# A change to a kernel

A Trainium2 kernel in raw Bass. Each change is traced through the code before it is run; then its result is given, and at the end why.

## The inputs

From the reference program:

~~~python
D_MODEL = 1024
BATCH = 1
SEQ = 256
DEPTH = 2
D_FF = 2816
NORM_EPS = 1e-6
LRU_WIDTH = 512
LRU_HEADS = 8
LRU_HEAD_DIM = LRU_WIDTH // LRU_HEADS
LRU_CONV_WIDTH = 4
LRU_C = 8.0
MLA_HEADS = 8
QK_NOPE_DIM = 64
QK_ROPE_DIM = 32
V_HEAD_DIM = 64
Q_LORA_RANK = 384
KV_LORA_RANK = 256
ROPE_THETA = 10000.0
Q_BLOCK = 128
CONV_CH = 512
CONV_WIDTH = 31
N_BRANCH = 3
IN_A = 2 * LRU_WIDTH
IN_B = Q_LORA_RANK + KV_LORA_RANK + QK_ROPE_DIM
IN_C = 2 * CONV_CH
IN_G = N_BRANCH * D_MODEL
D_IN = IN_A + IN_B + IN_C + IN_G
MAX_POS_OFFSET = 4096
HEAD_DIM = 64
FOX_HEADS = 4
NSA_HEADS = 8
NSA_KV_GROUPS = 2
DIL_HEADS = 4
MIX_WIDTH = (FOX_HEADS + NSA_HEADS + DIL_HEADS) * HEAD_DIM
DIL_PATTERNS = ((128, 1), (512, 4), (2048, 16))
ROPE_THETA_2 = 500000.0
ROPE_DIM = HEAD_DIM // 4
CMP_BLOCK = 32
CMP_STRIDE = 16
CMP_HIDDEN = 4 * HEAD_DIM
SEL_BLOCK = 64
SEL_TOPK = 16
NSA_WINDOW = 512
CONV_WIDTH_2 = 3
RMS_EPS = 1e-6
NEG_INF = -1e30
FORCE_SCORE = 1e9
N_IN = sum(IN_SPLITS)
def setup_inputs(seed=0):
    out = dict(first_inputs(seed))
    for name, value in second_inputs(seed + 1).items():
        if name != "x":
            out[name + "_2"] = value
    return out
def setup_inputs(seed=0):
    import zlib
    import numpy as np
    out = dict(_drawn_inputs(seed))
    spreads = {}
    factors = {'ffn1_norm': 3.328,
     'lru_b_gate': 32.303,
     'q_norm': 8.0,
     'kv_norm': 5.043,
     'conv_ln_g': 2.842,
     'ffn2_norm': 3.959,
     'b_nsa_gate_2': 8.0,
     'cmp_pos_k_2': 4.987,
     'conv_b_2': 4.937,
     'conv_ln_b': 5.925,
     'conv_b_out': 3.657}
    for name, (base, spread) in spreads.items():
        noise = np.random.default_rng([zlib.crc32(name.encode()), seed]).standard_normal(out[name].shape)
        drawn = base * np.exp(spread * noise) if base else spread * noise
        out[name] = __import__('jax').numpy.asarray(drawn.astype(out[name].dtype))
    for name, factor in factors.items():
        out[name] = (out[name] * factor).astype(out[name].dtype)
    return out
~~~

## The kernel

This version passes the check below. Parts that the changes do not touch are left out, as marked.

~~~python
import concourse.bass as bass
from concourse import mybir
from contextlib import ExitStack
import numpy as np
F32 = mybir.dt.float32
F32R = mybir.dt.float32r
I32 = mybir.dt.int32
ACT = mybir.ActivationFunctionType
ALU = mybir.AluOpType
AX = mybir.AxisListType
T = 256
P = 128
D = 1024
KT = D // P
DEPTH = 2
# ... lines 16 to 22 left out
FFN_AHEAD = 4
# ... lines 24 to 56 left out
CONST, NCONST = columns([("ones", P), ("ident", P), ("causal", 384), ("freq1", 1), ("phase1", 1), ("eps", 1), ("tiny", 1),
# ... lines 58 to 85 left out
FREER = dict(pb="a", pc="v", pa="a", stat_lat="a", uq="v", uk="a", uv="a", lr="a", li="a", S="v", T="a", V="v",
             A="v", C="a", B="v", O="v", stat_mu="v", stat_ln="a", stat="a", up="v", down="v") | {("pa", 0): "v", ("pa", 1): "v"}
FIXED_BANK = dict(stat_lat=7, stat_mu=7, stat_ln=7, stat=7, T=6, V=7)
class Groups:
    def __init__(self, steps, freer=FREER, fixed=FIXED_BANK):
        self.mark, self.bank, self.freer = {}, {}, {}
        marks = 0
# ... lines 93 to 98 stand in the diff
                continue
            if kind.startswith("up"):
                main, bank = i % 4, i % 4
            elif kind.startswith("down"):
                bank = 2 + i % 2
                main = 3
            elif kind == "S":
                bank = 4 + i % 2
            elif kind == "cmp":
# ... lines 108 to 124 left out
        self.marks, self.last = marks, last
class Signal:
    def __init__(self, sem, per, ahead=0):
        self.sem, self.per, self.ahead = sem, per, ahead
# ... lines 129 to 136 left out
    last = {("lr", 0): ("li", 1), ("uq", 0): ("uq", 1), ("uq", 2): ("uq", 3), ("uk", 0): ("uv", 1)}
# ... lines 138 to 142 left out
FOX_HEADS, NSA_HEADS, DIL_HEADS, HD = 4, 8, 4, 64
GROUPS = 2
ATTN_SCALE = HD ** -0.5
CMP_BLOCK, CMP_STRIDE = 32, 16
N_CMP = (T - CMP_BLOCK) // CMP_STRIDE + 1
SLOT = 16
# ... lines 149 to 151 left out
VB_COLS = 288
KC, VC, NQ, KS, KW, FQ, FK, DQ, DK, FGATE = 0, 1, 2, 6, 7, 8, 10, 12, 14, 16
F_TILES = [(2 * i, 2 * i + 1) for i in range(8)] + [(16,)]
ROTATED = {0: (KC,), 1: (2, 3), 2: (4, 5), 3: (KS, KW), 6: (12, 13), 7: (14, 15)}
HEADS2 = [(kind, i, e) for i in range(4) for e in range(2) for kind in ("sel", "win")] \
    + [(kind, i, e) for kind in ("fox", "dil") for i in range(2) for e in range(2)]
NSA_LAST = 16
LAST_OF_TILE = {n for n in range(16) if n % 4 == 3} | {n for n in range(16, 24) if n % 2}
# ... lines 160 to 185 stand in the diff
UNIT_ORDER2 = [g for g in STEPS2 if g[0] in ("f", "va", "vb", "ca", "cmp", "O")]
UNIT_BLOCKS2 = dict(f=16, va=16, vb=4 * VB_COLS // P, ca=16, cmp=16, O=16)
UNITS2 = [8 if u == ("f", 8) else UNIT_BLOCKS2[u[0]] for u in UNIT_ORDER2] + FFN_UNITS
FFN2_AT = len(UNIT_ORDER2)
UNIT_OF2 = {u: n for n, u in enumerate(UNIT_ORDER2)}
def layer_steps2():
    return (STEPS2[:2] + [("stat", 0)] + STEPS2[2:] + [("stat", 1)] + [("up0", j) for j in range(2)] + [("stat", 2)] + [("up0", j) for j in range(2, FT)]
            + [("down0", t) for t in range(KT)] + [("stat", 3)])
def used_marks2(mark):
    both = {("va", 0): ("va", 1), ("vb", 0): ("vb", 1)}
# ... lines 196 to 205 left out
LAYER2_AT = [DEPTH * len(UNITS1) + l * len(UNITS2) for l in range(DEPTH)]
def build(nc, io):
    with ExitStack() as ctx:
        def sbuf(name, shape, dt=F32, stack=ctx):
            return stack.enter_context(nc.sbuf_tensor(name, shape, dt))
# ... lines 211 to 218 left out
        scr = sbuf("scr", [P, KT, T])
# ... lines 220 to 227 left out
        ident = const[:, CONST["ident"]:CONST["ident"] + P]
# ... lines 229 to 276 left out
        with ExitStack() as phase:
# ... lines 278 to 282 left out
            h1 = sbuf("h1", [P, 4, 2 * SLOT], F32, phase)
            h_rep = sbuf("h_rep", [P, 2, 4, 2 * SLOT], F32, phase)
            k_cmp = sbuf("k_cmp", [P, 2 * SLOT], F32, phase)
            v_cmp = sbuf("v_cmp", [P, HD], F32, phase)
            v_own = sbuf("v_own", [P, NSA_HEADS, HD], F32, phase)
            h1_rows = v_own[:].rearrange("p (a h) d -> p a (h d)", a=2)
            p_cmp = sbuf("p_cmp", [P, 2 * NSA_HEADS, SLOT], F32, phase)
# ... lines 290 to 298 stand in the diff
            win_hi = sbuf("win_hi", [P, WIN], F32R, phase)
            win_lo = sbuf("win_lo", [P, WIN], F32R, phase)
            o2_hi = sbuf("o2_hi", [P, 8, T], F32R, phase)
            o2_lo = sbuf("o2_lo", [P, 8, T], F32R, phase)
            decay = sbuf("decay", [FOX_HEADS, 5, T], F32, phase)
        merged = scr
        banks = [ctx.enter_context(nc.psum_tensor(f"bank{b}", [P, 512], F32)) for b in range(8)]
# ... lines 306 to 315 left out
        class Work:
# ... lines 317 to 323 left out
            def done(self, layer, group, more=0):
                return self.done_sem(layer, self.g.mark[group] + more)
# ... lines 326 to 344 left out
            def freed_sem(self, group):
                return self.freed[self.g.freer[group][0]].sem
# ... lines 347 to 417 left out
        n2 = Norms("2", 4, 2)
# ... lines 419 to 423 left out
        rotated = signal("rotated", 6)
        win_cleared = signal("win_cleared", 1)
        win_copied = signal("win_copied", 1)
        win_made = signal("win_made", 1)
        win_hi_ready = signal("win_hi_ready", 1)
        win_split = signal("win_split", 1)
# ... lines 430 to 439 left out
        max2_ready = signal("max2_ready", len(HEADS2))
        exp2_ready = signal("exp2_ready", len(HEADS2))
        sums2_ready = signal("sums2_ready", len(HEADS2))
        probs2_ready = signal("probs2_ready", len(HEADS2))
# ... lines 444 to 452 left out
        def load_unit(sp, s, src, more=0):
# ... lines 454 to 456 left out
            sp.dma_start(raw[:, s % RAW_SLOTS, 0:n], src).then_inc(stream.raw_full[s % RAW_SLOTS].sem, 16)
        def split_hi(act, s, more=0, half=0):
# ... lines 459 to 463 left out
            act.activation(w_hi[:, s % SPLIT_SLOTS, 0:n], raw[:, s % RAW_SLOTS, 0:n], ACT.Copy).then_inc(stream.hi_ready.sem, 1)
        def split_lo(dve, s, more=0):
            n = stream.units[s] * P
            dve.wait_ge(stream.hi_ready.sem, more + (s + 1))
            dve.tensor_tensor(w_lo[:, s % SPLIT_SLOTS, 0:n], raw[:, s % RAW_SLOTS, 0:n],
                              w_hi[:, s % SPLIT_SLOTS, 0:n].bitcast(F32), ALU.subtract).then_inc(stream.lo_ready.sem, 1)
        def weights_ready(pe, s, more=0):
            pe.wait_ge(stream.lo_ready.sem, more + (s + 1))
        class Splitter:
            def __init__(self, one, units):
                self.one, self.next, self.units = one, 0, units
            def until(self, s):
                while self.next <= min(s, self.units - 1):
                    self.one(self.next)
                    self.next += 1
# ... lines 479 to 503 left out
        def by_tiles(pe, work, l, groups, tile_ready, tile_used=None, stat_after=None, stat=None):
# ... lines 505 to 525 left out
        def norm_pe(pe, work, nm, l, n, tokens=False):
            pe.wait_ge(*nm.sq_summed(l, KT * n + KT))
            pe.wait_ge(*work.bank_free(l, ("stat", n)))
# ... lines 529 to 531 left out
            pe.wait_ge(*nm.sq_ready(l, KT * n + KT))
# ... lines 533 to 538 left out
        def norm_act_root(act, work, nm, l, n, into, width=T):
            act.preload_act_table_set(LOG_EXP)
            act.wait_ge(*work.done(l, ("stat", n)))
            act.activation(into[:, 0:width], work.out(("stat", n))[:, 0:width], ACT.Ln, scale=1.0 / D, bias=eps_col)
            act.drain().then_inc(work.freed_sem(("stat", n)), 1)
            act.activation(into[:, 0:width], into[:, 0:width], ACT.Exp, scale=-0.5).then_inc(nm.std_ready.sem, 1)
# ... lines 545 to 548 left out
        def raw_high(act, nm, t, gain):
            act.activation(h_hi[:, t], x[:, t], ACT.Identity, scale=gain).then_inc(nm.h_hi_ready.sem, 1)
        def raw_low(dve, nm, l, m, t, gain):
            dve.wait_ge(*nm.h_hi_ready(l, t + (KT * m + 1)))
            dve.scalar_tensor_tensor(h_lo[:, t], x[:, t], gain, h_hi[:, t].bitcast(F32), ALU.mult,
                                     ALU.subtract).then_inc(nm.h_ready.sem, 1)
        def scale_x(pool, nm, l, std_at):
            pool.wait_ge(*nm.std_ready(l, std_at))
            for t in range(KT):
                pool.tensor_tensor(scr[:, t], x[:, t], rinv[:, 0:T], ALU.mult).then_inc(nm.x_scaled.sem, 1)
        def true_high(act, nm, l, gain, work, last_raw):
            for t in range(KT):
                act.wait_ge(*nm.x_scaled(l, t + 1))
                act.wait_ge(*(nm.raw_used(l, t + 1) if t < KT - 1 else work.done(l, last_raw)))
                act.activation(h_hi[:, t], scr[:, t], ACT.Identity, scale=gain(t)).then_inc(nm.true_hi_ready.sem, 1)
# ... lines 564 to 568 left out
        def square(act, nm, l, k, src, parity):
            act.wait_ge(*nm.sq_summed(l, k - 2))
            act.activation(sq[:, parity], src, ACT.Square).then_inc(nm.sq_ready.sem, 1)
# ... lines 572 to 583 left out
        def ffn_pe(pe, work, nm, l, w, at, n, m, hidden, raw_units):
            up, down = f"up{w}", f"down{w}"
# ... lines 586 to 633 left out
        def ffn_act(act, l, w, at, then, split):
            up, down, work = f"up{w}", f"down{w}", work1
# ... lines 636 to 663 left out
        def ffn_dve(dve, l, w, at, n, then, split):
            up, down, work = f"up{w}", f"down{w}", work1
# ... lines 666 to 708 left out
        def load_loop(sp, src, at, count, skip=0):
# ... lines 710 to 729 left out
        def softmax_dve_max(dve, work, l, g, scale, bias, probs, row, parity, signal_):
            dve.wait_ge(*work.done(l, g))
            dve.scalar_tensor_tensor(probs[:, parity, :], work.out(g)[:, 0:384], scale, bias, ALU.mult,
                                     ALU.add).then_inc(work.freed_sem(g), 1)
            dve.drain()
            dve.tensor_reduce(row[:, 8 * parity:8 * parity + 1], probs[:, parity, 0:P], AX.X, ALU.max, negate=True)
            dve.tensor_reduce(row[:, 8 * parity + 1:8 * parity + 2], probs[:, parity, P:384], AX.X, ALU.max,
                              negate=True).then_inc(signal_.sem, 1)
        def softmax_act_exp(act, probs, row, parity, ready, signal_):
            act.wait_ge(*ready)
            act.activation(probs[:, parity, 0:P], probs[:, parity, 0:P], ACT.Exp, bias=row[:, 8 * parity:8 * parity + 1],
                           accum_out=row[:, 8 * parity + 2:8 * parity + 3])
            act.activation(probs[:, parity, P:384], probs[:, parity, P:384], ACT.Exp,
                           bias=row[:, 8 * parity + 1:8 * parity + 2],
                           accum_out=row[:, 8 * parity + 3:8 * parity + 4]).then_inc(signal_.sem, 1)
        def due(i, heads):
            return ([i - 1] if i else []) + ([i] if i == heads - 1 else [])
        def softmax_dve_sums(dve, row, parity, ready, signal_, gates=None):
            dve.wait_ge(*ready)
            inv = row[:, 8 * parity + 4:8 * parity + 6]
            last = dve.reciprocal(inv, row[:, 8 * parity + 2:8 * parity + 4])
            if gates is not None:
                dve.drain()
                last = dve.tensor_tensor(inv, inv, gates, ALU.mult)
            last.then_inc(signal_.sem, 1)
        def softmax_act_norm(act, probs, row, parity, ready, signal_):
            act.wait_ge(*ready)
            act.activation(probs[:, parity, 0:P], probs[:, parity, 0:P], ACT.Identity,
                           scale=row[:, 8 * parity + 4:8 * parity + 5])
            act.activation(probs[:, parity, P:384], probs[:, parity, P:384], ACT.Identity,
                           scale=row[:, 8 * parity + 5:8 * parity + 6]).then_inc(signal_.sem, 1)
# ... lines 761 to 764 left out
        BRANCH_VEC = dict(A=0, C=16, B=8)
# ... lines 766 to 864 left out
        def mixer1_act(act, l, split):
            work, at1 = work1, LAYER1_AT[l] + MIX1_AT
            for kind, i in EVAC1:
# ... lines 868 to 877 left out
                if kind == "pb":
                    act.wait_ge(*work.done(l, g))
                    for half in range(2):
                        t, src = 2 * i + half, out[:, half * T:half * T + T]
# ... lines 882 to 908 left out
                elif kind == "pa":
# ... lines 910 to 913 left out
                    else:
                        act.wait_ge(*work.done(l, g))
                        act.activation(pad_r[:, i, LRU_TAPS - 1:], out[:, 0:T], ACT.Identity, bias=col("b_pa", i))
                        act.activation(gelu[:, i], out[:, T:2 * T], ACT.Gelu_apprx_tanh,
                                       bias=col("b_pa", 4 + i)).then_inc(work.freed_sem(g), 1)
# ... lines 919 to 931 left out
                elif kind in ("lr", "li"):
                    act.wait_ge(*work.done(l, g))
                    into, bias = (r_g, "lru_br") if kind == "lr" else (i_g, "lru_bi")
# ... lines 935 to 954 left out
                elif kind == "T":
                    act.wait_ge(*work.done(l, g))
                    if i >= 2:
                        act.wait_ge(*work.done(l, ("V", i // 2 - 1)))
                    act.activation(probs_t1[:, i % 2, :], out[:, 0:384], ACT.Copy).then_inc(work.freed_sem(g), 1)
                elif kind == "V":
                    act.wait_ge(*work.done(l, g))
                    act.activation(o1_hi[:, i], out[:, 0:T], ACT.Copy).then_inc(o_hi_ready.sem, 1)
                elif kind in ("A", "B", "C"):
                    n = "ABC".index(kind) * KT + i
                    act.wait_ge(*work.done(l, g))
                    if n >= 2:
                        act.wait_ge(*merge_step(l, n - 1))
                    last = act.activation(gate[:, i % 2], out[:, 0:T], ACT.Tanh, scale=0.5,
                                          bias=derived[:, BRANCH_VEC[kind] + i:BRANCH_VEC[kind] + i + 1])
                    if kind == "C":
                        act.activation(y_b[:, i % 2], out[:, T:2 * T], ACT.Identity,
                                       bias=col("b_pw", i)).then_inc(work.freed_sem(g), 1)
                        act.wait_ge(*merge_step(l, n + 1))
                        act.activation(m_hi[:, i], merged[:, i], ACT.Copy).then_inc(m_hi_ready.sem, 1)
# ... lines 975 to 977 left out
                elif kind == "stat_ln":
                    act.preload_act_table_set(LOG_EXP)
                    act.wait_ge(*work.done(l, g))
                    act.activation(std[:], out[:, 0:T], ACT.Ln, scale=1.0 / 512, bias=eps_col)
                    act.drain().then_inc(work.freed_sem(g), 1)
                    act.activation(std[:], std[:], ACT.Exp, scale=-0.5).then_inc(ln_std.sem, 1)
# ... lines 984 to 988 left out
                    act.activation(cv_hi[:], conv[:], ACT.Copy).then_inc(cv_hi_ready.sem, 1)
# ... lines 990 to 1027 left out
        def mixer1_dve(dve, l, split):
# ... lines 1029 to 1044 left out
            def low_merged(i):
                dve.wait_ge(*m_hi_ready(l, i + 1))
                dve.tensor_tensor(m_lo[:, i], merged[:, i], m_hi[:, i].bitcast(F32), ALU.subtract).then_inc(m_split.sem, 1)
# ... lines 1048 to 1050 left out
            for kind, i in EVAC1:
# ... lines 1052 to 1055 left out
                if kind == "pa":
# ... lines 1057 to 1070 left out
                    if i < RAW_UNITS1:
                        dve.wait_ge(*work.done(l, g))
                        dve.tensor_tensor(pad_r[:, i, LRU_TAPS - 1:], out[:, 0:T], rinv[:, 0:T], ALU.mult)
                        dve.tensor_tensor(gelu[:, i], out[:, T:2 * T], rinv[:, 0:T], ALU.mult).then_inc(work.freed_sem(g), 1)
# ... lines 1075 to 1086 left out
                elif kind == "pb" and i == 0:
                    dve.wait_ge(*xa_hi_ready(l, 1))
                    dve.tensor_tensor(xa_lo[:], xa[:], xa_hi[:].bitcast(F32), ALU.subtract).then_inc(xa_split.sem, 1)
                elif g == ("li", 1):
                    dve.wait_ge(*decay_ready(l, 1))
                    dve.tensor_tensor(r_g[:], ratio, r_g[:], ALU.subtract).then_inc(ratio_ready.sem, 1)
# ... lines 1093 to 1102 left out
                elif kind == "stat_lat":
# ... lines 1104 to 1111 left out
                    dve.tensor_tensor(lat_lo[:], lat[:], lat_hi[:].bitcast(F32), ALU.subtract).then_inc(lat_split.sem, 1)
                    dve.wait_ge(*ya_hi_ready(l, 1))
                    dve.tensor_tensor(ya_lo[:], xa[:], ya_hi[:].bitcast(F32), ALU.subtract).then_inc(ya_split.sem, 1)
                elif kind == "pc":
                    dve.wait_ge(*sig_ready(l, i + 1))
                    dve.scalar_tensor_tensor(glu[:, i, CONV_TAPS - 1:], out[:, 0:T], col("b_pc", i), gate[:, i % 2],
                                             ALU.add, ALU.mult).then_inc(work.freed_sem(g), 1)
# ... lines 1119 to 1124 left out
                elif kind == "uq":
# ... lines 1126 to 1132 left out
                    dve.tensor_tensor(b, view[96:128], trig1[96:128].unsqueeze(1).to_broadcast([32, 2, T]),
                                      ALU.mult).then_inc(work.freed_sem(g), 1)
# ... lines 1135 to 1139 left out
                elif kind == "S":
                    if i >= 2:
                        dve.wait_ge(*work.done(l, ("T", i - 2)))
# ... lines 1143 to 1145 left out
                elif kind == "V":
                    dve.wait_ge(*o_hi_ready(l, i + 1))
                    dve.tensor_tensor(o1_lo[:, i], out[:, 0:T], o1_hi[:, i].bitcast(F32), ALU.subtract).then_inc(work.freed_sem(g), 1)
                elif kind in ("A", "B", "C"):
                    if kind == "A":
                        convolve(TAPS_AT[kind])
                        dve.wait_ge(*gate_ready(l, i + 1))
                        dve.scalar_tensor_tensor(merged[:, i], gate[:, i % 2], 1.0, out[:, T:2 * T], ALU.add,
                                                 ALU.mult).then_inc(work.freed_sem(g), 1)
# ... lines 1155 to 1162 left out
                    else:
                        dve.wait_ge(*gate_ready(l, KT + i + 1))
                        dve.scalar_tensor_tensor(sq[:, i % 2], gate[:, i % 2], 1.0, out[:, T:2 * T], ALU.add,
                                                 ALU.mult).then_inc(work.freed_sem(g), 1)
                    dve.drain()
                    dve.tensor_tensor(merged[:, i], merged[:, i], sq[:, i % 2], ALU.add).then_inc(merge_step.sem, 1)
                    if kind == "B":
                        split.until(at1 + UNIT_OF[g] + AHEAD)
                        convolve(TAPS_AT[kind] if i < MU_AFTER - 1 else 4 * CONV_TAPS)
                        if i == KT - 1:
                            dve.wait_ge(*cv_hi_ready(l, 1))
                            dve.tensor_tensor(cv_lo[:], conv[:], cv_hi[:].bitcast(F32), ALU.subtract).then_inc(cv_split.sem, 1)
# ... lines 1175 to 1178 left out
                elif kind == "stat_mu":
                    dve.wait_ge(*work.done(l, g))
                    dve.tensor_scalar(std[:], out[:, 0:T], 1.0 / 512, None, ALU.mult).then_inc(work.freed_sem(g), 1)
                    dve.drain()
                    dve.tensor_tensor(conv[:], conv[:], std[:].unsqueeze(1).to_broadcast([P, 4, T]),
                                      ALU.subtract).then_inc(centred.sem, 1)
# ... lines 1185 to 1188 left out
                elif kind == "O":
                    dve.wait_ge(*work.done(l, g))
# ... lines 1191 to 1193 left out
                    dve.drain().then_inc(work.freed_sem(g), 1)
# ... lines 1195 to 1202 left out
        def c2(name, n=0, rows=slice(0, P), width=1):
            return const2[rows, CONST2[name] + n:CONST2[name] + n + width]
        def v2(name, n=0, rows=slice(0, P), width=1):
            return vec[rows, bass.ds(n + VEC2[name], width)]
        def head2(n):
            kind, i, e = HEADS2[n]
            rows = slice(64 * e, 64 * e + 64)
            if kind in ("sel", "win"):
                keys, at = (KS, 0) if kind == "sel" else (KW, GROUPS * HD)
                head = i + 4 * e
                values = [v2b[:, m, at + e * HD:at + (e + 1) * HD] for m in range(2)]
                return rows, NQ + i, keys, values, causal, gates2[:, :, 3 * head + (1 if kind == "sel" else 2)]
            head = 2 * i + e
            q, k, at, bias = (FQ, FK, 0, fox_bias[:, head]) if kind == "fox" else (DQ, DK, 256, c2("dil", width=384))
            return rows, q + i, k + i, [v2a[:, m, at + head * HD:at + (head + 1) * HD] for m in range(2)], bias, None
        qk_rot = sq[:].rearrange("p a t -> p (a t)")
        def mixer2_pe(pe, l):
            work, at2 = work2, LAYER2_AT[l]
            work.wait_banks_free(pe, l, [("f", 1), ("f", 2)])
            weights_ready(pe, at2 + 1)
            first_products(pe, n2, work, l, 0, [(("f", i + 1), at2 + i) for i in range(2)], lambda: None)
# ... lines 1224 to 1229 stand in the diff
                from_psum = {"R": [("f", i)], "SC": [("c2", 0)], "ct": [("cmp", 1)], "S": [("f", 5)] if i == 16 else [], "V": [("T", i)],
                             "W": [("T", i)], "J": [("TC", 0)]}.get(kind, [])
                work.wait_banks_free(pe, l, [("O", n) for n in range(4)] if g == ("K", 0) else [g] if opens else [], from_psum)
                if g == ("K", 0):
                    weights_ready(pe, at2 + UNIT_OF2["O", 3])
                if g in UNIT_OF2 and kind != "O":
                    s = at2 + UNIT_OF2[g]
                    weights_ready(pe, s)
                if kind == "f":
                    for half, t in enumerate(F_TILES[i]):
# ... lines 1240 to 1252 left out
                elif kind in ("ca", "cmp"):
                    pe.wait_ge(*win_split(l, 1))
# ... lines 1255 to 1271 left out
                elif kind == "SC":
                    pe.wait_ge(*rotated(l, 3))
# ... lines 1274 to 1282 left out
                elif kind == "cum":
                    pe.wait_ge(*decay_summed(l, 1))
                    for half in range(2):
                        last = pe.matmul(out[:, half * T:half * T + T], c2("pick", P * (2 * i + half), slice(0, FOX_HEADS), P),
                                         decay[:, 3], start=True, stop=True)
                elif kind == "S":
                    rows, q, k, _, _, _ = head2(i)
                    need = {0: 3, 20: 6}.get(i)
                    if need:
                        pe.wait_ge(*rotated(l, need))
                    out = work.out(g)
                    pe.matmul(out[:, 0:P], feat[rows, q, 0:P], feat[rows, k, 0:P], start=True, stop=True)
                    last = pe.matmul(out[:, P:3 * P], feat[rows, q, P:2 * P], feat[rows, k], start=True, stop=True)
# ... lines 1296 to 1302 stand in the diff
                    into = out[64 * e:64 * e + 64, 0:T]
                    more = what == "win"
                    pe.matmul(into, values[0], probs_t2[:, i % 2, 0:T], start=not more, stop=False, skip_group_check=more)
                    last = pe.matmul(into[:, P:T], values[1], probs_t2[:, i % 2, T:T + P], start=False, stop=True,
                                     skip_group_check=more)
                elif kind == "J":
# ... lines 1309 to 1311 left out
                elif kind in ("K", "O"):
                    if kind == "K" or i == 0:
                        pe.wait_ge(*o2_split(l, O_NEEDS[i if kind == "K" else KT - 1]))
# ... lines 1315 to 1325 left out
        def tile_of(n):
            kind, i, _ = HEADS2[n]
            return O2_TILE[kind] + i
        SPLIT_AT = {("J", 0): 1, ("J", 1): 2, ("W", 17): 3, ("W", 19): 4, ("W", 21): 5, ("W", 23): 6}
        def win_views(tile, par, e):
            v = feat[64 * e:64 * e + 64, tile].rearrange("p (n j a) -> p a j n", j=8, a=2)
            return v[:, par, :, 0:N_CMP], v[:, par, :, 1:N_CMP + 1]
        def mixer2_act(act, l, split):
            work, at2 = work2, LAYER2_AT[l]
# ... lines 1335 to 1361 stand in the diff
                    act.activation(v2b[:, i], out[:, 0:VB_COLS], ACT.Identity,
                                   scale=rinv[:, T + i:T + i + 1]).then_inc(work.freed_sem(g), 1)
                    if i == 1:
                        act.wait_ge(*gate_sums(l, 1))
                        act.activation(gates2[:], gates2[:], ACT.Sigmoid).then_inc(gates_ready.sem, 1)
                elif kind == "cmp":
                    act.activation(h1_rows[:, i], out[:, 0:2 * P], ACT.Gelu_apprx_tanh).then_inc(work.freed_sem(g), 1)
                elif kind == "ct":
                    act.activation(h1[:], out.rearrange("p (a c) -> p a c", a=4)[:, :, 0:2 * SLOT], ACT.Copy).then_inc(work.freed_sem(g), 1)
                elif kind == "c2":
                    act.activation(v_cmp[:], out[:, P:P + HD], ACT.Copy)
                    act.activation(k_cmp[0:64, 0:SLOT], out[0:64, 0:SLOT], ACT.Copy)
                    act.activation(k_cmp[64:P, SLOT:2 * SLOT], out[64:P, 0:SLOT], ACT.Copy).then_inc(work.freed_sem(g), 1)
                elif kind == "SC":
                    act.wait_ge(*cmp_shifted(l, 1))
                    act.activation(p_cmp[:], p_cmp[:], ACT.Exp).then_inc(cmp_exp.sem, 1)
# ... lines 1378 to 1386 stand in the diff
                    act.activation(probs_t2[:, i % 2, :], out[:, 0:384], ACT.Copy).then_inc(work.freed_sem(g), 1)
                elif kind == "W" and i < NSA_LAST:
                    act.activation(scr[:, HEADS2[i][1]], out[:, 0:T], ACT.Copy).then_inc(work.freed_sem(g), 1)
                elif kind == "W":
                    act.activation(o2_hi[:, tile_of(i)], out[:, 0:T], ACT.Copy).then_inc(o2_hi_ready.sem, 1)
                elif kind == "J":
                    act.wait_ge(*joined(l, i + 1))
# ... lines 1394 to 1403 stand in the diff
                dve.wait_ge(*forget_exp(l, 1))
                yield from log1p_steps(dve, decay[:, 2], decay[:, 4], decay[:, 1], decay[:, 3])
                dve.scalar_tensor_tensor(decay[:, 1], decay[:, 0], 0.0, decay[:, 4], ALU.min, ALU.subtract)
                dve.memset(decay[:, 2], 0.0)
# ... lines 1408 to 1410 left out
            forget = forget_steps()
            dve.memset(k_cmp[:], 0.0)
            dve.memset(win[:], 0.0).then_inc(win_cleared.sem, 1)
            dve.wait_ge(*n2.std_ready(l, 1))
# ... lines 1415 to 1424 stand in the diff
                if kind == "R":
                    tiles = ROTATED[i]
                    n, width = len(tiles), len(tiles) * T
                    part = feat[:, tiles[0]:tiles[0] + n]
# ... lines 1429 to 1431 left out
                    dve.wait_ge(*work.done(l, g))
                    dve.tensor_tensor(rot, out[:, 0:width].rearrange("p (a t) -> p a t", t=T), wide(sin2), ALU.mult).then_inc(work.freed_sem(g), 1)
                    dve.tensor_tensor(part, part, wide(cos2), ALU.mult)
                    dve.drain()
                    dve.tensor_tensor(part, part, rot, ALU.add).then_inc(rotated.sem, 1)
                elif g == ("f", 8):
                    dve.wait_ge(*work.done(l, g))
                    dve.tensor_tensor(decay[:, 0], out[0:FOX_HEADS, 0:T], rinv[0:FOX_HEADS, 0:T],
                                      ALU.mult).then_inc(work.freed_sem(g), 1)
                    dve.drain()
                    dve.tensor_scalar(decay[:, 0], decay[:, 0], v2("b_forget", rows=slice(0, FOX_HEADS)), None, ALU.add)
                    dve.drain()
# ... lines 1444 to 1457 stand in the diff
                    dve.tensor_tensor(gates2[:], v2b[:, :, 256:280], bias, ALU.add).then_inc(gate_sums.sem, 1)
                elif kind == "ct":
                    dve.wait_ge(*work.taken(l, g))
                    for t in range(2):
                        last = dve.tensor_copy(h_rep[:, t], h1[:, 2 + t].unsqueeze(1).to_broadcast([P, 4, 2 * SLOT]))
                    last.then_inc(rep_ready.sem, 1)
                elif kind == "c2":
                    dve.wait_ge(*work.taken(l, g))
                    dve.tensor_tensor(v_own[:], v_cmp[:].unsqueeze(1).to_broadcast([P, NSA_HEADS, HD]),
                                      c2("own", width=NSA_HEADS).unsqueeze(2).to_broadcast([P, NSA_HEADS, HD]),
                                      ALU.mult).then_inc(own_ready.sem, 1)
                elif kind == "SC":
                    dve.wait_ge(*work.done(l, g))
                    per_q = lambda ap, q: ap[:, 8 * q:8 * q + 8]
                    mask = lambda name, q: c2(name, SLOT * q, width=SLOT).unsqueeze(1).to_broadcast([P, NSA_HEADS, SLOT])
                    src = out[:, 0:2 * NSA_HEADS * SLOT].rearrange("p (h n) -> p h n", n=SLOT)
# ... lines 1474 to 1476 left out
                    last.then_inc(work.freed_sem(g), 1)
# ... lines 1478 to 1480 left out
                    dve.tensor_tensor(p_cmp[:], p_cmp[:], spread(0), ALU.subtract).then_inc(cmp_shifted.sem, 1)
# ... lines 1482 to 1498 left out
                elif kind == "cum":
                    dve.wait_ge(*work.done(l, g))
                    for half in range(2):
                        h = 2 * i + half
                        c = out[:, half * T:half * T + T]
                        dve.tensor_tensor(fox_bias[:, h, 0:P], causal[:, 0:P], c[:, 0:P], ALU.subtract)
                        last = dve.tensor_tensor(fox_bias[:, h, P:384], causal[:, P:384], c, ALU.subtract)
# ... lines 1506 to 1526 stand in the diff
                    dve.wait_ge(*work.done(l, g))
                    dve.tensor_tensor(pair, pair, halves(out[:, :]), ALU.add).then_inc(work.freed_sem(g), 1)
                    dve.drain().then_inc(joined.sem, 1)
                    dve.wait_ge(*o2_hi_ready(l, SPLIT_AT[g]))
                    dve.tensor_tensor(o2_lo[:, 2 + 2 * i:4 + 2 * i], pair, o2_hi[:, 2 + 2 * i:4 + 2 * i].bitcast(F32),
                                      ALU.subtract).then_inc(o2_split.sem, 1)
        def post_norm_dve(dve, l, n, m):
            dve.wait_ge(*n2.std_ready(l, n + 1))
            pair = lambda ap, t: ap[:, t:t + 2]
            for t in range(0, KT + 2, 2):
                if t < KT:
                    dve.tensor_tensor(pair(scr, t), pair(scr, t), std[:].unsqueeze(1).to_broadcast([P, 2, T]), ALU.mult)
                if t:
                    dve.tensor_tensor(pair(x, t - 2), pair(x, t - 2), pair(scr, t - 2), ALU.add).then_inc(x_new.sem, 2)
# ... lines 1541 to 1548 left out
        def ffn2_act(act, l, split):
            up, down, work, at = "up0", "down0", work2, LAYER2_AT[l] + FFN2_AT
            wcol = lambda j, half, tap: v2("conv_w", j + tap * 2 * FT + half * FT)
            bcol = lambda j, half: v2("conv_b", j + half * FT)
            def high_part(j, more):
                act.wait_ge(*hid2_made(l, more + (j + 1)))
                act.activation(hid_hi[:, more + j], hid[:, j % 2], ACT.Copy).then_inc(hid2_hi_ready.sem, 1)
            def gated(j, more, split_next):
                parity, raw_ = j % 2, j < RAW_UNITS2
                src = scaled[:, parity] if raw_ else banks[j % 4]
# ... lines 1559 to 1561 left out
                act.wait_ge(*(work.taken(l, (up, j)) if raw_ else work.done(l, (up, min(j, 4)), more + max(j - 4, 0))))
                act.activation(silu, src[:, 0:T], ACT.Identity, scale=wcol(more + j, 0, 2), bias=bcol(more + j, 0))
                act.activation(conv2[:, parity], src[:, T:2 * T], ACT.Identity, scale=wcol(more + j, 1, 2),
                               bias=bcol(more + j, 1)).then_inc(last_tap_ready.sem, 1)
# ... lines 1566 to 1568 left out
                act.wait_ge(*(raw_taps_ready(l, j + 1) if raw_ else work.taken(l, (up, 0), more + j)))
# ... lines 1570 to 1580 left out
            def output(t, more):
                act.wait_ge(*work.done(l, (down, 0), more * 2 + 2 * t))
                square(act, n2, l, more + (KT * 3 + t + 1), banks[2 + t % 2][:, 0:T], t % 2)
                act.activation(scr[:, more + t], banks[2 + t % 2][:, 0:T], ACT.Identity,
                               scale=v2("norm3", more + t)).then_inc(work.freed["a"].sem, 1)
# ... lines 1586 to 1595 left out
        def ffn2_dve(dve, l, split):
            up, work, at = "up0", work2, LAYER2_AT[l] + FFN2_AT
            wcol = lambda j, half, tap: v2("conv_w", j + tap * 2 * FT + half * FT)
            def low_part(j, more):
                dve.wait_ge(*hid2_hi_ready(l, more + (j + 1)))
                dve.tensor_tensor(hid_lo[:, more + j], hid[:, j % 2], hid_hi[:, more + j].bitcast(F32),
                                  ALU.subtract).then_inc(hid2_ready.sem, 1)
            def gated(j, more, split_next):
                out, parity, silu = banks[j % 4], j % 2, gate_half(j)
                if j < RAW_UNITS2:
                    dve.wait_ge(*work.done(l, (up, j)))
# ... lines 1607 to 1638 left out
        def rotary(e, table, pos, whole, part, freq, phase, done):
# ... lines 1640 to 1654 left out
            e.tensor_scalar(table, table, -3.1415925, None, ALU.max).then_inc(done.sem, 1)
# ... lines 1656 to 1666 left out
        def _(sp):
# ... lines 1668 to 1684 left out
            for l in range(DEPTH):
                for s in range(FFN2_AT):
                    load_unit(sp, LAYER2_AT[l] + s, packed(io["w2"], UNITS2, s, l)[0])
                    if s == 3:
                        if l == 0:
                            sp.wait_ge(*work1.done(DEPTH - 1, ("down1", KT - 1)))
# ... lines 1691 to 1715 left out
        def _(act):
# ... lines 1717 to 1741 left out
            act.wait_ge(*turned2(0, 2))
            act.activation(cos2[:], cos2[:], ACT.Sin)
            act.activation(sin2[:], sin2[:], ACT.Sin).then_inc(trig2_ready.sem, 1)
            for l in range(DEPTH):
                raw_of_new(act, l, 0)
# ... lines 1747 to 1755 stand in the diff
                ffn2_act(act, l, split)
                act.drain().then_inc(vec2_free.sem, 1)
                norm_act_root(act, work2, n2, l, 3, std)
        @block.vector
        def _(dve):
            split = Splitter(lambda s: split_lo(dve, s), len(ALL_UNITS))
            for s in (work1.done_sem, work1.freed["v"], work1.freed["a"], n1.sq_summed, vec_free,
                      work2.done_sem, work2.freed["v"], work2.freed["a"], n2.sq_summed, vec2_free):
# ... lines 1764 to 1783 left out
            for l in range(DEPTH):
                for t in range(KT):
                    raw_low(dve, n2, l, 0, t, gain2(l, 0, t))
                if l == 0:
                    dve.wait_ge(*trig2_ready(0, 1))
# ... lines 1789 to 1798 stand in the diff
                post_norm_dve(dve, l, 3, 1)
        @block.gpsimd
        def _(pool):
            pool.wait_ge(consts_in.sem, 16)
            sum_squares(pool, n1, 0, 1)
            pool.wait_ge(pos_in.sem, 32)
            pool.tensor_copy(scr[:, 1], pos_i)
# ... lines 1806 to 1834 left out
        for half in range(2):
# ... lines 1836 to 1860 left out
    for kind, n in UNIT_ORDER1:
# ... lines 1862 to 1873 left out
        elif kind in branches:
# ... lines 1875 to 1905 left out
    freq, phase = np.zeros((P, 1)), np.zeros((P, 1))
# ... lines 1907 to 1922 left out
def mixer2_units(i, l):
# ... lines 1924 to 1929 left out
    va = np.concatenate([w["fv"], w["dv"]], axis=1)
    vb = pad(np.concatenate([w["vs"], w["vw"], w["ng"]], axis=1), VB_COLS)
# ... lines 1932 to 1935 left out
    for kind, n in UNIT_ORDER2:
        if kind == "f":
            out.append(tiles_of(tiles, F_TILES[n]))
        elif kind in ("va", "vb"):
            out.append(unit(tile_blocks((va if kind == "va" else vb)[512 * n:512 * n + 512])))
        elif kind in ("ca", "cmp"):
# ... lines 1942 to 2003 left out
~~~

## The check

Each version is built for the chip and then run in the instruction-level simulator with its race detector on. The run must end, and the outputs must be finite and agree with the reference within bounds. A version can fail by a data race, a semaphore race, a deadlock, NaN or inf, wrong values, a read of memory that it has not written, or a refusal by the build. The simulator fills memory that was never written with NaN and refuses most reads of bytes that still belong to an earlier tile.

## Change 1, to the kernel above

~~~diff
--- before.py
+++ after.py
@@ -93,6 +93,8 @@
         self.freed_until, main, last, self.before = {"a": 0, "v": 0}, 0, {}, {}
         for kind, i in steps:
             g = (kind, i)
+            if kind in NOT_ON_PE:
+                continue
             if kind == "K":
                 marks += 1
                 self.mark[g] = marks
@@ -160,26 +162,29 @@
 O2_TILE = dict(fox=0, sel=2, win=2, dil=6)
 O_ORDER = [2, 3, 4, 5, 0, 1, 6, 7]
 O_NEEDS = [1, 1, 2, 2, 3, 4, 5, 6]
-MIX2_FIRST = [("f", 1), ("f", 2), ("f", 3), ("R", 1), ("f", 0), ("R", 3), ("R", 2), ("vb", 0), ("vb", 1)]
-MIX2_BESIDE = {0: [("R", 0)], 1: [("f", 8)], 3: [("va", 0)], 4: [("va", 1)], 5: [("ca", 0), ("cmp", 0)], 6: [("f", 4)],
-               7: [("ca", 1), ("cmp", 1)], 8: [("f", 5), ("ct", 0)], 9: [("c2", 0)], 10: [("SC", 0), ("f", 6)], 11: [("cum", 0)],
-               12: [("TC", 0), ("f", 7)], 13: [("cum", 1), ("R", 6)], 14: [("R", 7), ("J", 0)], 16: [("K", 0)], 17: [("K", 1)],
-               19: [("J", 1)], 20: [("K", 2)], 22: [("K", 3)], 24: [("K", 4)], 26: [("K", 5)]}
+MIX2_FIRST = [("f", 1), ("f", 2), ("f", 3), ("vb", 0), ("vb", 1), ("R", 1), ("f", 0), ("R", 3), ("R", 2), ("R", 0)]
+MIX2_BESIDE = {0: [("f", 8)], 1: [("win", 0), ("va", 0)], 2: [("win", 1), ("va", 1)], 3: [("win", 2), ("f", 4)], 4: [("win", 3)],
+               5: [("win", 4), ("f", 5)], 7: [("ca", 0), ("cmp", 0)], 8: [("ca", 1), ("cmp", 1)], 9: [("ct", 0)],
+               10: [("f", 6), ("c2", 0)], 11: [("cum", 0)], 12: [("SC", 0), ("f", 7)], 13: [("cum", 1), ("R", 6)],
+               14: [("R", 7), ("TC", 0)], 16: [("J", 0)], 17: [("K", 0)], 18: [("K", 1)], 20: [("J", 1)], 21: [("K", 2)], 23: [("K", 3)],
+               25: [("K", 4)], 27: [("K", 5)]}
+NOT_ON_PE = ("win",)
+PROBS2 = 4
 def second_steps():
     s = list(MIX2_FIRST)
     values = lambda n: ("W" if n in LAST_OF_TILE else "V", n)
-    for n in range(len(HEADS2) + 3):
+    for n in range(len(HEADS2) + 4):
         if n < len(HEADS2):
             s.append(("S", n))
-        if 0 <= n - 2 < len(HEADS2):
-            s.append(("T", n - 2))
-        if n - 3 >= 0:
-            s.append(values(n - 3))
+        if 0 <= n - 3 < len(HEADS2):
+            s.append(("T", n - 3))
+        if n - 4 >= 0:
+            s.append(values(n - 4))
         s += MIX2_BESIDE.get(n, [])
     return s + [("O", i) for i in range(4)]
 STEPS2 = second_steps()
 FREER2 = dict(f="v", R="v", va="a", vb="a", ca=None, cmp="a", ct="a", c2="a", SC="v", TC="a", cum="v", S="v", T="a", V=None, W="v",
-              J="v", O="a", stat="a", up="v", down="a") | {("W", n): "a" for n in range(NSA_LAST)}
+              J="v", O="v", stat="a", up="v", down="a") | {("W", n): "a" for n in range(NSA_LAST)}
 FIXED_BANK2 = dict(stat=7, T=6, V=7, W=7, J=6) | {("O", i): i for i in range(4)}
 WIN = 2 * 512 + 96
 O2_UNITS = [(0, 1), (2, 3), (4, 5), (6, 7)]
@@ -290,9 +295,9 @@
             p_cmp_t = sbuf("p_cmp_t", [P, T], F32, phase)
             row_cmp = sbuf("row_cmp", [P, 2, 2 * NSA_HEADS], F32, phase)
             fox_bias = sbuf("fox_bias", [P, FOX_HEADS, 384], F32, phase)
-            probs2 = sbuf("probs2", [P, 3, 384], F32, phase)
-            probs_t2 = sbuf("probs_t2", [P, 2, 384], F32, phase)
-            row2 = sbuf("row2", [P, 24], F32, phase)
+            probs2 = sbuf("probs2", [P, PROBS2, 384], F32, phase)
+            probs_t2 = scr[:, 4:7].rearrange("p a t -> p (a t)").rearrange("p (b c) -> p b c", b=2)
+            row2 = sbuf("row2", [P, 8 * PROBS2], F32, phase)
         with ExitStack() as phase:
             feat = sbuf("feat", [P, 17, T], F32, phase)
             win = sbuf("win", [P, WIN], F32, phase)
@@ -1224,6 +1229,8 @@
             norm_pe(pe, work, n2, l, 0, tokens=True)
             pe.wait_ge(consts2_in.sem, 16)
             for kind, i in STEPS2[2:]:
+                if kind in NOT_ON_PE:
+                    continue
                 g = (kind, i)
                 out = work.out(g)
                 opens = kind not in ("V", "W", "cmp", "K", "O") or (kind in ("V", "W") and HEADS2[i][2] == 0 and HEADS2[i][0] != "win")
@@ -1296,7 +1303,7 @@
                 elif kind == "T":
                     pe.wait_ge(*probs2_ready(l, i + 1))
                     for b in range(3):
-                        last = pe.transpose(out[:, b * P:(b + 1) * P], probs2[:, i % 3, b * P:(b + 1) * P], ident)
+                        last = pe.transpose(out[:, b * P:(b + 1) * P], probs2[:, i % PROBS2, b * P:(b + 1) * P], ident)
                 elif kind in ("V", "W"):
                     what, _, e = HEADS2[i]
                     values = head2(i)[3]
@@ -1335,27 +1342,29 @@
             for kind, i in STEPS2:
                 g = (kind, i)
                 out = work.out(g)
-                if g in UNIT_OF2:
+                if g in UNIT_OF2 and kind != "O":
                     split.until(at2 + UNIT_OF2[g] + AHEAD)
                 if g == ("K", 0):
                     split.until(at2 + UNIT_OF2["O", 3])
                 if kind in ("va", "vb", "cmp", "ct", "c2", "TC", "T", "W", "O"):
                     act.wait_ge(*work.done(l, g))
-                if g == ("R", 0):
-                    act.wait_ge(*win_cleared(l, 1))
-                    act.wait_ge(*rotated(l, 4))
-                    for which, tile in enumerate((KC, VC)):
-                        for par in range(2):
-                            for e in range(GROUPS):
-                                for upper, src in enumerate(win_views(tile, par, e)):
-                                    dst = win[64 * par:64 * par + 64, 512 * which:512 * which + 512].rearrange("p (j c) -> p j c", c=32)
-                                    last = act.activation(dst[:, 8 * upper:8 * upper + 8, SLOT * e:SLOT * e + N_CMP], src, ACT.Copy)
-                    last.then_inc(win_copied.sem, 1)
+                if kind == "win" and i < 4:
+                    which, par = i // 2, i % 2
+                    if i == 0:
+                        act.wait_ge(*win_cleared(l, 1))
+                        act.wait_ge(*rotated(l, 4))
+                    for e in range(GROUPS):
+                        for upper, src in enumerate(win_views((KC, VC)[which], par, e)):
+                            dst = win[64 * par:64 * par + 64, 512 * which:512 * which + 512].rearrange("p (j c) -> p j c", c=32)
+                            last = act.activation(dst[:, 8 * upper:8 * upper + 8, SLOT * e:SLOT * e + N_CMP], src, ACT.Copy)
+                    if i == 3:
+                        last.then_inc(win_copied.sem, 1)
+                elif g == ("win", 4):
+                    act.wait_ge(*win_made(l, 1))
+                    act.activation(win_hi[:], win[:], ACT.Copy).then_inc(win_hi_ready.sem, 1)
                 elif kind == "va":
                     act.activation(v2a[:, i], out[:, :], ACT.Identity, scale=rinv[:, T + i:T + i + 1]).then_inc(work.freed_sem(g), 1)
                     if i == 0:
-                        act.wait_ge(*win_made(l, 1))
-                        act.activation(win_hi[:], win[:], ACT.Copy).then_inc(win_hi_ready.sem, 1)
                         act.wait_ge(*forget_abs(l, 1))
                         act.activation(decay[:, 2], decay[:, 1], ACT.Exp, scale=-1.0).then_inc(forget_exp.sem, 1)
                 elif kind == "vb":
@@ -1378,9 +1387,9 @@
                 elif kind == "TC":
                     act.activation(p_cmp_t[:], out[:, 0:T], ACT.Copy).then_inc(work.freed_sem(g), 1)
                 elif kind == "S":
-                    softmax_act_exp(act, probs2, row2, i % 3, max2_ready(l, i + 1), exp2_ready)
+                    softmax_act_exp(act, probs2, row2, i % PROBS2, max2_ready(l, i + 1), exp2_ready)
                     for n in due(i, len(HEADS2)):
-                        softmax_act_norm(act, probs2, row2, n % 3, sums2_ready(l, n + 1), probs2_ready)
+                        softmax_act_norm(act, probs2, row2, n % PROBS2, sums2_ready(l, n + 1), probs2_ready)
                 elif kind == "T":
                     if i >= 2:
                         act.wait_ge(*work.done(l, ("W" if i - 2 in LAST_OF_TILE else "V", i - 2)))
@@ -1394,10 +1403,9 @@
                     act.activation(o2_hi[:, 2 + 2 * i:4 + 2 * i], scr[:, 2 * i:2 * i + 2], ACT.Copy).then_inc(o2_hi_ready.sem, 1)
                 elif kind == "O":
                     for half, t in enumerate(O2_UNITS[i]):
-                        src = out[:, half * T:half * T + T]
-                        square(act, n2, l, KT + t + 1, src, t % 2)
-                        last = act.activation(scr[:, t], src, ACT.Identity, scale=v2("norm1", t))
-                    last.then_inc(work.freed_sem(g), 1)
+                        square(act, n2, l, KT + t + 1, out[:, half * T:half * T + T], t % 2)
+                    if i in (0, 3):
+                        split.until(at2 + FFN2_AT + (0 if i == 0 else 1))
         def mixer2_dve(dve, l, split):
             work, at2 = work2, LAYER2_AT[l]
             def forget_steps():
@@ -1415,10 +1423,13 @@
             for kind, i in STEPS2:
                 g = (kind, i)
                 out = work.out(g)
-                if g in UNIT_OF2:
+                if g in UNIT_OF2 and kind != "O":
                     split.until(at2 + UNIT_OF2[g] + AHEAD)
                 if g == ("K", 0):
                     split.until(at2 + UNIT_OF2["O", 3])
+                if g == ("S", 6):
+                    dve.wait_ge(*win_hi_ready(l, 1))
+                    dve.tensor_tensor(win_lo[:], win[:], win_hi[:].bitcast(F32), ALU.subtract).then_inc(win_split.sem, 1)
                 if kind == "f" and i < 8:
                     dve.wait_ge(*work.done(l, g))
                     dve.tensor_tensor(feat[:, 2 * i:2 * i + 2], halves(out[:, :]), by_r(2), ALU.mult).then_inc(work.freed_sem(g), 1)
@@ -1444,14 +1455,12 @@
                     dve.tensor_scalar(decay[:, 1], decay[:, 0], -1.0, None, ALU.mult)
                     dve.drain()
                     dve.tensor_tensor(decay[:, 1], decay[:, 1], decay[:, 0], ALU.max).then_inc(forget_abs.sem, 1)
+                elif g == ("win", 4):
                     dve.wait_ge(*win_copied(l, 1))
                     for which, name in enumerate(("pos_k", "pos_v")):
                         w = win[:, 512 * which:512 * which + 512].rearrange("p (j c) -> p j c", c=32)
                         last = dve.tensor_tensor(w, w, v2(name, width=16).unsqueeze(2).to_broadcast([P, 16, 32]), ALU.add)
                     last.then_inc(win_made.sem, 1)
-                elif g == ("va", 0):
-                    dve.wait_ge(*win_hi_ready(l, 1))
-                    dve.tensor_tensor(win_lo[:], win[:], win_hi[:].bitcast(F32), ALU.subtract).then_inc(win_split.sem, 1)
                 elif g == ("vb", 1):
                     dve.wait_ge(*work.taken(l, g))
                     bias = v2("b_nsa", width=24).unsqueeze(1).to_broadcast([P, 2, 24])
@@ -1506,21 +1515,28 @@
                     last.then_inc(work.freed_sem(g), 1)
                 elif kind == "S":
                     bias, gate_ = head2(i)[4:]
-                    if i >= 3:
-                        dve.wait_ge(*work.done(l, ("T", i - 3)))
-                    softmax_dve_max(dve, work, l, g, ATTN_SCALE, bias, probs2, row2, i % 3, max2_ready)
+                    if i >= PROBS2:
+                        dve.wait_ge(*work.done(l, ("T", i - PROBS2)))
+                    softmax_dve_max(dve, work, l, g, ATTN_SCALE, bias, probs2, row2, i % PROBS2, max2_ready)
                     if 5 <= i <= 10:
                         for _ in range(3):
                             next(forget, None)
                     if i == 1:
                         dve.wait_ge(*gates_ready(l, 1))
                     for n in due(i, len(HEADS2)):
-                        softmax_dve_sums(dve, row2, n % 3, exp2_ready(l, n + 1), sums2_ready, head2(n)[5])
+                        softmax_dve_sums(dve, row2, n % PROBS2, exp2_ready(l, n + 1), sums2_ready, head2(n)[5])
                 elif kind == "W" and i >= NSA_LAST:
                     dve.wait_ge(*o2_hi_ready(l, SPLIT_AT[g]))
                     dve.tensor_tensor(o2_lo[:, tile_of(i)], out[:, 0:T], o2_hi[:, tile_of(i)].bitcast(F32),
                                       ALU.subtract).then_inc(work.freed_sem(g), 1)
                     dve.drain().then_inc(o2_split.sem, 1)
+                elif kind == "O":
+                    for half, t in enumerate(O2_UNITS[i]):
+                        dve.wait_ge(*n2.sq_ready(l, KT + O2_UNITS[i][1] + 1))
+                        last = dve.tensor_scalar(scr[:, t], out[:, half * T:half * T + T], v2("norm1", t), None, ALU.mult)
+                    last.then_inc(work.freed_sem(g), 1)
+                    if i in (0, 3):
+                        split.until(at2 + FFN2_AT + (0 if i == 0 else 1))
                 elif kind == "J":
                     pair = scr[:, 2 * i:2 * i + 2]
                     dve.wait_ge(*work.taken(l, ("W", 8 * i + 7)))
@@ -1747,9 +1763,9 @@
                 norm_act_root(act, work2, n2, l, 0, rinv, T + 2)
                 act.wait_ge(*vec2_full(l, 16))
                 mixer2_act(act, l, split)
-                split.until(LAYER2_AT[l] + FFN2_AT + FFN_AHEAD - 1)
                 norm_act_root(act, work2, n2, l, 1, std)
                 raw_of_new(act, l, 1)
+                split.until(LAYER2_AT[l] + FFN2_AT + FFN_AHEAD - 1)
                 norm_act_root(act, work2, n2, l, 2, rinv)
                 true_high(act, n2, l, lambda t: gain2(l, 1, t), work2, ("up0", RAW_UNITS2 - 1))
                 act.preload_act_table_set(SILU)
@@ -1789,10 +1805,10 @@
                     dve.wait_ge(consts2_in.sem, 16)
                 dve.wait_ge(*vec2_full(l, 16))
                 mixer2_dve(dve, l, split)
-                split.until(LAYER2_AT[l] + FFN2_AT + FFN_AHEAD - 1)
                 post_norm_dve(dve, l, 1, 0)
                 for t in range(KT):
                     raw_low(dve, n2, l, 1, t, gain2(l, 1, t))
+                split.until(LAYER2_AT[l] + FFN2_AT + FFN_AHEAD - 1)
                 true_low(dve, n2, l, lambda t: gain2(l, 1, t))
                 ffn2_dve(dve, l, split)
                 dve.drain().then_inc(vec2_free.sem, 1)
~~~

### Trace

1. Diff in order:
   - `Groups` skips kinds in `NOT_ON_PE`.
   - `MIX2_FIRST` and `MIX2_BESIDE` are reordered with `("win", 0..4)` added. T now lags S by 3 and V/W by 4. `PROBS2 = 4`.
   - O is freed by "v".
   - `probs2` has 4 slots, `row2` 32 columns, and `probs_t2` becomes a view of `scr[:, 4:7]`.
   - PE skips win and transposes slot `i % 4`.
   - ACT spreads the window copies over win 0 to 3, with the high part in win 4. ACT O keeps only the squares.
   - DVE adds the positions in win 4, makes `win_lo` at S 6, and writes O into `scr`.
   - Splits to `FFN_AHEAD` move after `raw_of_new` and `raw_low`.

2. Do the win steps have marks or banks? The `continue` comes before any mark, and PE skips them too, so done counts agree. ACT and DVE still call `work.out(("win", 0))`. K also takes a `continue` in `Groups` before the bank choice, and the loops already call `work.out(g)` for K. A missing bank is thus apparently tolerated; the body of `out` is left out. No win branch uses `out`.

3. Unit order: f1, f2, f3, vb0, vb1, f0, f8 and so on. `UNIT_ORDER2`, `UNITS2`, `UNIT_OF2` and the packing in `mixer2_units` all derive from `STEPS2`, and win is not in the kind filter. `first_products` still takes f1 and f2, equal to `STEPS2[:2]`. ca0, cmp0, ca1, cmp1 keep their order.

4. Window chain. R order is 1, 3, 2, 0, so `rotated(l, 4)` follows R 0, which is in `MIX2_FIRST`. ACT win 0 comes after S 1, and f0 (VC) precedes R 0 on DVE. ACT win 3 (n=4) increments `win_copied`. DVE win 4 (n=5) waits for it and increments `win_made`. ACT win 4 waits for that and increments `win_hi_ready`. DVE waits for it on entering S 6. PE waits for `win_split` at ca 0, n=7, after it issued S 6 and S 7. DVE needs nothing from ca before S 6. No cycle.

5. Forget gate: f8 at n=0 gives `forget_abs`, ACT va0 at n=1 waits for it and gives `forget_exp`, and DVE first asks for it at S 5. Six S steps with three `next` calls each remain ahead of cum 0 at n=11.

6. vb moved ahead of the first R. ACT reads `rinv[:, T + i]`, which ACT wrote in `norm_act_root`. Does the earlier path through DVE and R vanish, leaving a stale read? ACT calls `split.until` for f1, f2, f3 and the vb units in between, and then waits for PE's vb mark. The Trainium skill's Vector engine page reports the same staleness for a ScalarE accumulator output used as the next op's scale, and that one intervening op removes it for DVE. The ACT lines between include split activations unless all those units were split earlier; `AHEAD` is left out. `gate_sums` on DVE waits for `taken`, then ACT waits for `gate_sums`, so no cycle there.

7. Softmax ring. DVE S i, i=4: waits for done of T 0. PE order at n=3 is S 3, T 0, so T 0 precedes S 4. T 0 needs `probs2_ready(1)`, given by ACT at S 1. Middle: S 12 waits T 8, issued at n=11. Last: S 23 waits T 19, at n=22. Row slots reach 8·3+5=29, under 32. ACT T i waits for V or W i−2, issued at n=i+2, before T i at n=i+3. T 23 is at n=26 and W 23 at n=27, the last trip of range(28).

8. `probs_t2`: 3·256 = 768 = 2·384 columns, F32, inside `scr` tiles 4 to 6. Who else uses these bytes? W below 16 writes tiles 0 to 3, and J reads and writes 0 to 3. At layer 1, `post_norm_dve(l=0, 3)` reads tiles 4 to 7 on DVE before S 0, and T 0 depends on S 0 through `max2_ready`. DVE O writes tiles 4 to 6 after `sq_ready`, which follows O's done mark, after PE's last V/W. The pool's `scale_x` runs after a later norm. Printed lines close this; lines 1482 to 1498 are left out.

9. SBUF: `probs2` grows by 1536 bytes and `row2` by 32; `probs_t2` returns 3072. The phase shrinks.

10. J and K. J 0 (n=16) needs W 7 (n=11) and TC (n=14). J 1 (n=20) needs W 15 (n=19). o2_hi order: J 0, J 1, W 17 (n=21), W 19 (n=23), matching `SPLIT_AT`. K 0 to K 5 need 1, 1, 2, 2, 3, 4; K 2 at 21 follows J 1, K 4 at 25 follows W 17, K 5 at 27 follows W 19. After K 0 at n=17 only S, T, V/W and J run, in banks 4 to 7, so accumulating banks 0 to 3 stay untouched.

11. Rotations: S 20 needs 6, and R 6 and R 7 are at 13 and 14, after f6 (10) and f7 (12). Fox tiles 8 to 11 come from f4 (3) and f5 (5). SC at 12 follows c2 at 10.

12. O on DVE. Do ACT and DVE meet in one bank? DVE waits for `sq_ready` KT+2, KT+4, KT+6, KT+8, the second square of that bank, so ACT has left it. DVE then frees the bank, after both readers. `tensor_scalar` from PSUM to fp32 SBUF with a pointer scalar is legal. FREER2 and the increment both say "v".

13. Same-engine read-after-write: DVE writes `scr[:, 7]` and `post_norm_dve` later reads `scr`. No drain stands between. The first read is of tiles 0 and 1, written three O units earlier. Tiles 6 and 7 are read after a split and three other multiplies. The stale case needs adjacency.

14. Splits: at O 0 both engines reach FFN2_AT, at O 3 FFN2_AT+1, after done of O 0 and O 3, so older slots are releasable. PE's two first up units need only these. Units up to +3 are split after `raw_of_new` on ACT and `raw_low` on DVE; neither depends on those units. ACT and DVE orders match, so `hi_ready` feeds `lo_ready` with no cycle.

15. Weighing: no fault follows from the printed lines. The riskiest new access is `probs_t2` inside `scr`, closed by the PE done mark behind `sq_ready` and by ACT's wait for V/W i−2. Residual risk lies in the early vb scale read of `rinv` and the left-out compression lines. The forecast is a pass.

Verdict before the run: it passes the check (chance of passing: 77 in 100).

### Result

The version failed with a data race.

~~~text
RaceCondition: Single-core race (core 0)
READ(scr) without proper synchronization with prior op WRITE(scr) which is DVE instruction #1434, but this READ is only synchronized with DVE instructions through #1433.
Prior Instruction I-17037 : DVE TensorScalarPtr wait:S[sq_ready_2]>=10 out=[dt.float32@scr_set:[[2048, 128], [1, 256]]] in=[dt.float32@bank0_set:[[512, 128], [1, 256]], dt.float32@vec_set:[[505, 128], [1, 1]]] op0=AluOpType.mult reverse0=False op1=AluOpType.bypass reverse1=False apply_transpose=False is_tensor_scalar_addr=False is_scalar_tensor_tensor=False is_tensor_tensor_scan=False negate_second_output=False 
Current Instruction I-17057 : DVE TensorTensor wait:S[std_ready_2]>=2 out=[dt.float32@scr_set:[[2048, 128], [1, 512]]] in=[dt.float32@scr_set:[[2048, 128], [1, 512]], dt.float32@std_set:[[256, 128], [0, 2], [1, 256]]] op=AluOpType.mult 
~~~

## Trying a fix

Step 13 names this undrained pair but excuses it by distance. I-17037, DVE #1434, is O 0's `tensor_scalar` into `scr` (`sq_ready` >= 10); I-17057 is `post_norm_dve`'s multiply at `std_ready` >= 2, covered only through #1433. A drain must separate the O writes from that read.

~~~diff
--- before.py
+++ after.py
@@ -1806,4 +1806,5 @@
                 dve.wait_ge(*vec2_full(l, 16))
                 mixer2_dve(dve, l, split)
+                dve.drain()
                 post_norm_dve(dve, l, 1, 0)
                 for t in range(KT):
~~~

The drain follows all eight O writes on DVE, so every `scr` tile is complete before the first multiply. It waits on no semaphore and changes no count or allocation, so no deadlock comes from it. The remaining risk is a second fault that the early stop hid: the delayed splits up to `FFN_AHEAD`, or layer 1, where `probs_t2` reuses `scr`. The printed orderings cover both, so a pass is expected. Chance of passing: 88 in 100.

The patched version passed the check.

The pass confirms that the drain closes the reported race and that nothing behind it fails the check; the patched version was not run on a chip. The patch cures the fault and keeps the whole change. "A drain must separate" is too strong: a wait on an increment from the last copy would also order the read. The drain could also stand in the O branch after that copy.

## Why change 1 failed

The deciding rule comes from the message: DVE queue order alone does not cover this read. Before the change ACT wrote these tiles, and `norm_act_root` drained ACT ahead of the `std_ready` increment for which DVE waits. With DVE as writer, that wait does not reach back to its copies: by the printed lines, stat 1 waits for the summed squares and for its own bank, not for the copies, and the sole increment on the copies frees the O bank.

On a chip, harm is not shown. The Trainium skill's Vector engine page reports stale reads between consecutive DVE ops and says one intervening op removes them. Here the other copies lie between, and even tiles 6 and 7 have other multiplies between. The page also says a same-engine read-after-write is treated as needing a semaphore. Not run.

The trace in hindsight. Step 13 went wrong. It found the right pair, noted "No drain stands between", and closed it by distance: "The stale case needs adjacency". That is a measurement of the chip, used as if it were the race detector's rule.

The printed code warned of this only in part. DVE drains before `rot` is added to `part` and before `inv` is multiplied, but in both places the op just before the drain writes what the next op reads, so these drains do not settle the case with distance.

Step 12 checked PSUM and the bank's release but not who next reads `scr`. Step 15 was then wrong that "no fault follows from the printed lines". It ranked `probs_t2` as riskiest; no run reported a fault there, and the patched version keeps it. The `rinv` risk in step 6 also drew no report.

To carry over. When a write moves to the engine that later reads the buffer, check that a drain or a waited semaphore still covers the write. Instructions in between may avoid the measured stale read without satisfying the race detector.
